# A change to a kernel

A Trainium2 kernel in raw Bass. Each change is traced through the code before it is run; then its result is given, and at the end why.

## The inputs

From the reference program:

~~~python
D_MODEL = 1024
BATCH = 1
SEQ = 256
DEPTH = 1
DA_HEADS = 8
DA_HEAD_DIM = 64
DA_V_DIM = 2 * DA_HEAD_DIM
DA_QK_W = DA_HEADS * 2 * DA_HEAD_DIM
DA_V_W = DA_HEADS * DA_V_DIM
Q_BLOCK = 128
DIL_PAIRS = ((128, 1), (512, 4), (2048, 16))
DIL_HEADS_PER_GROUP = 4
DIL_HEADS = DIL_HEADS_PER_GROUP * len(DIL_PAIRS)
DIL_HEAD_DIM = 64
DIL_W = DIL_HEADS * DIL_HEAD_DIM
DIL_OUT_W = DIL_HEADS_PER_GROUP * DIL_HEAD_DIM
N_BRANCH = 2
IN_COLS = 2 * DA_QK_W + DA_V_W + 3 * DIL_W + N_BRANCH * D_MODEL
ROPE_THETA = 500000.0
ROT_DIM = 16
D_FF = 2816
EPS = 1e-6
NEG = -1e30
N_META = 16
D_HY = 512
HY_GROUPS = 8
HY_SHORT = 3
HY_EMB = 33
HY_BANDS = (HY_EMB - 1) // 2
HY_FFN = 64
HY_TARGET = 1e-2
HY_DECAY_HI = 0.3
HY_DECAY_LO = 1.5
D_RG = 1024
RG_HEADS = 8
RG_HEAD_DIM = D_RG // RG_HEADS
RG_CONV = 4
RG_C = 8.0
PEER_HEADS = 8
N_KEYS = 128
N_EXPERTS = N_KEYS * N_KEYS
D_KEY = 256
D_HALF = D_KEY // 2
PEER_TOPK = 16
PEER_CHUNK = 16
D_IN = 3 * D_HY + 2 * D_RG + 2 * D_MODEL
def setup_inputs(seed=0):
    out = dict(first_inputs(seed))
    for name, value in second_inputs(seed + 1).items():
        if name != "x":
            out[name + "_2"] = value
    return out
def setup_inputs(seed=0):
    import zlib
    import numpy as np
    out = dict(_drawn_inputs(seed))
    spreads = {}
    factors = {'g_final_2': 8.287,
     'g_mix_2': 2.815,
     'b_gate_2': 7.675,
     'hy_conv_b_2': 2.895,
     'hy_b1_2': 2.889,
     'hy_freq_2': 8.0,
     'rg_gate_b_2': 27.47,
     'g_ffn_2': 30.728,
     'rg_conv_b_2': 6.03}
    for name, (base, spread) in spreads.items():
        noise = np.random.default_rng([zlib.crc32(name.encode()), seed]).standard_normal(out[name].shape)
        drawn = base * np.exp(spread * noise) if base else spread * noise
        out[name] = __import__('jax').numpy.asarray(drawn.astype(out[name].dtype))
    for name, factor in factors.items():
        out[name] = (out[name] * factor).astype(out[name].dtype)
    return out
~~~

## The kernel

This version passes the check below. Parts that the changes do not touch are left out, as marked.

~~~python
import math
from contextlib import ExitStack
import numpy as np
import concourse.bass as bass
from concourse import mybir
F32 = mybir.dt.float32
F32R = mybir.dt.float32r
I32 = mybir.dt.int32
U32 = mybir.dt.uint32
BF16 = mybir.dt.bfloat16
ALU = mybir.AluOpType
ACT = mybir.ActivationFunctionType
# ... lines 13 to 47 left out
SIX = ("ffn1", "qk", "va", "vd", "ffn2", "rgx", "hyena", "wq")
FIVE = ("rgg", "gl", "rgout", "out2")
STAGES = [
    ("ffn1", 3 * FT), ("qk", 28), ("va", KT), ("vd", KT), ("gates", 16), ("proj_b", 2), ("proj_a", 8),
    ("out1", 8), ("ffn2", 3 * FT), ("rgx", 8), ("hyena", 12), ("rggate", 4), ("rgg", 8), ("gl", 16),
    ("hyout", 4), ("rgout", 8), ("out2", 8), ("wq", 16), ("experts", 2 * NK),
]
START, N_CHUNKS = {}, 0
for _name, _n in STAGES:
    START[_name] = N_CHUNKS
    N_CHUNKS += _n
def _split_plan():
    by, hi, lo, before, slot = [], [], [], [], []
# ... lines 61 to 112 left out
def build(nc, x_d, meta_d, pos_d, stream_d, cols_d, w1_d, w2_d, w3_d, zt_d, decay_d, dft_d, idft_d, mask_d, sq_d, keys_d, out_d):
    with ExitStack() as ctx:
# ... lines 115 to 122 left out
        ring = sb("ring", [P, NS, CW])
# ... lines 124 to 270 left out
        chunk_done = sem("chunk_done")
        hi_ready = sem("hi_ready")
        lo_pool, lo_dve = sem("lo_pool"), sem("lo_dve")
# ... lines 274 to 424 left out
        def _(pool):
# ... lines 426 to 455 left out
            for n in range(EARLY):
                lo(START["rgx"] + n)
            pool.wait_ge(early_lo, KT)
            run(START["rgx"] + EARLY, START["rggate"] - START["rgx"] - EARLY)
# ... lines 460 to 477 left out
        def _(act_e):
# ... lines 479 to 517 left out
            def hi_to(c):
                for n in range(todo[0], c + 1):
                    if BY[n]:
                        hi(n)
                todo[0] = c + 1
# ... lines 523 to 529 left out
            for k in range(KT):
# ... lines 531 to 533 left out
                if k == KT // 2 - 1:
                    hi_to(0)
            hi_to(2)
            for k in range(KT):
                if k == KT // 2:
                    hi_to(3)
                squared_in(0, k, real(x, k))
            hi_to(4)
            root(0, T)
            A(spare, eps_full, ACT.Silu)
            hi_to(5)
            def ffn(f, base):
# ... lines 546 to 554 left out
                hi_to(base + 7)
# ... lines 556 to 586 left out
            hi_to(START["qk"] + 2)
            token_roots(0, START["ffn1"])
            hi_to(START["qk"] + 3)
# ... lines 590 to 592 left out
            hi_to(START["qk"] + 4)
            root(2, T)
            hi_to(START["qk"] + 5)
# ... lines 596 to 601 left out
            for n in range(28):
                hi_to(START["qk"] + n + 5)
                between(n)
            hi_to(START["vd"] + 4)
# ... lines 606 to 609 left out
            hi_to(START["gates"] + 2)
# ... lines 611 to 618 left out
                for c in range(2):
                    for q in range(2):
                        A(da_p[:, hd % 2, 2 * c + q, :], ps[:, 2 * (hd % 2) + c, q * T:(q + 1) * T], ACT.Exp,
                          bias=small[:, 48 + 8 * (hd % 2) + 2 * c + q:49 + 8 * (hd % 2) + 2 * c + q],
                          accum_out=small[:, 80 + 8 * (hd % 2) + 2 * c + q:81 + 8 * (hd % 2) + 2 * c + q]).then_inc(da_exp, 1)
            da_exps(0)
            for hd in range(DA_H):
                if hd + 1 < DA_H:
                    da_exps(hd + 1)
                hi_to(START["gates"] + hd + 3)
                act_e.wait_ge(da_turned, hd + 1)
                if hd >= 2:
                    act_e.wait_ge(da_out, hd - 1)
                A(da_at[:, hd % 2, :], ps[:, 6, :], ACT.Copy).then_inc(da_tcopied, 1)
            def dl_exps(j):
                act_e.wait_ge(dl_nbias, 2 * (j + 1))
                o = 98 + 10 * (j % 2)
                for q in range(2):
                    A(dl_p[j % 2][:, :, q, :], dl_p[j % 2][:, :, q, :], ACT.Exp, bias=small[:, o + q:o + 1 + q],
                      accum_out=small[:, o + 6 + q:o + 7 + q]).then_inc(dl_exp, 1)
            def dl_copy(j):
                act_e.wait_ge(dl_turned, j + 1)
                if j >= 2:
                    act_e.wait_ge(dl_out, j // 2)
                A(dl_pt[j % 2][:, :, :, :].rearrange("p a b c -> p a (b c)"), ps[:, 3 * (j % 2):3 * (j % 2) + 3, :], ACT.Copy).then_inc(dl_tcopied, 1)
            act_e.wait_ge(da_out, DA_H)
            A(ot[:, DA_H - 1, :], ps[:, 7, 0:T], ACT.Copy).then_inc(ot_ready, 1)
            for pair in range(DIL_H // 2):
                for j in (2 * pair, 2 * pair + 1):
                    dl_exps(j)
                    hi_to(START["gates"] + DA_H + 3 + j + pair)
                for j in (2 * pair, 2 * pair + 1):
                    hi_to(min(START["gates"] + DA_H + 5 + j + pair, START["proj_b"] - 1))
                    dl_copy(j)
                if pair == 0:
                    act_e.wait_ge(dl_scores, 2)
                    for hd in range(DA_H):
                        act_e.wait_ge(ot_ready, hd + 1)
                        A(merged[:, hd, :], ot[:, hd, :], ACT.Square).then_inc(sub_sq, 1)
                    act_e.wait_ge(dl_out, 1)
                    A(odt[:, 0, :], ps[:, 7, 0:T], ACT.Copy).then_inc(od_ready, 1)
            act_e.wait_ge(sub_var, 1)
            A(sub_root_t, sub_root_t, ACT.Sqrt).then_inc(sub_std, 1)
            for hd in range(DA_H):
                act_e.wait_ge(oa_ready, hd + 1)
                A(oa_parts[:, 0, hd, :], oa[:, hd, :], ACT.Copy).then_inc(oa_hi, 1)
            hi_to(START["proj_a"] + 2)
            act_e.wait_ge(gate_copied, 13)
            A(sg[:, 0:13, :], sg[:, 0:13, :], ACT.Sigmoid).then_inc(sg_ready, 1)
            act_e.wait_ge(gate_copied, 2 * KT)
            A(sg[:, 13:16, :], sg[:, 13:16, :], ACT.Sigmoid).then_inc(sg_ready, 1)
            for n in range(KT):
                hi_to(START["proj_a"] + n + 3)
                act_e.wait_ge(merged_ready, n + 1)
                A(merged_parts[:, 0, n, :], mix_bank(n), ACT.Copy).then_inc(merged_hi, 1)
            for n in range(KT):
                hi_to(START["out1"] + n + 4)
                if n == KT - 2:
                    sqrt_table()
                act_e.wait_ge(chunk_done, START["out1"] + n + 1)
                squared_in(3, n, out1_bank(n))
                if n == KT - 1:
                    root(3, T)
                A(h[:, n, 0:T], out1_bank(n), ACT.Copy, scale=col("g_post_mix", n)).then_inc(gy_ready, 1)
            for k in range(KT):
                act_e.wait_ge(x_ready, KT + k + 1)
                scaled_hi(4, k, "g_pre_ffn2")
            hi_to(START["ffn2"] + 4)
            root(4, T)
            ffn(1, START["ffn2"])
            sqrt_table()
            hi_to(START["rgx"] + 2)
            token_roots(1, START["ffn2"])
            hi_to(START["rgx"] + 3)
            act_e.wait_ge(loaded_small, 16 * N_SMALL)
            for k in range(KT):
                act_e.wait_ge(x_ready, 2 * KT + k + 1)
                A(early_rgx[0][:, k, :], x[:, k, :], ACT.Copy, scale=col(NORMS[6], k)).then_inc(early_hi, 1)
                squared_in(6, k, x[:, k, :], L)
            hi_to(START["rgx"] + 4)
            root(6, L)
            hi_to(START["rgx"] + 5)
            input_hi(0, L)
            for n in range(RT):
                if n < EARLY:
                    act_e.wait_ge(early_scaled, n + 1)
                else:
                    act_e.wait_ge(chunk_done, START["rgx"] + n + 1)
                for d in range(2):
                    A(xc[d][:, n, :], in2_bank(n)[:, 0 if d == 0 else NM:L], ACT.Identity, scale=col("rg_conv_w_2", 4 * d * RT + n), bias=col("rg_conv_b_2", d * RT + n)).then_inc(rg_tap, 1)
                hi_to(START["rgx"] + n + 5)
            for n in range(12):
                part = (2, 1, 0)[n // 4] * HYT + n % 4
                act_e.wait_ge(chunk_done, START["hyena"] + n + 1)
                A(hu[:, n, :], in2_bank(RT + n)[:, 0:L], ACT.Identity, scale=col("hy_conv_w_2", 12 + part), bias=col("hy_conv_b_2", part)).then_inc(hy_tap, 1)
                hi_to(min(START["hyena"] + n + 5, START["rggate"] - 1))
            for d in range(2):
                for g in range(2):
                    for t in range(RT):
                        n = (2 * d + g) * RT + t
                        if t < RT - 1:
                            act_e.wait_ge(rg_gated, (2 * d + g) * (RT - 1) + t + 1)
                        else:
                            act_e.wait_ge(chunk_done, START["rggate"] + 2 * d + g + 1)
                        gate = side_bank(n)[:, 0:L if d == 0 else T]
                        A(r_g[d][:, t, :] if g == 0 else gate, gate, ACT.Sigmoid, bias=col("rg_gate_b_2", n)).then_inc(rg_sig, 1)
                    if d == 0 and g == 0:
                        for n in range(3):
                            act_e.wait_ge(vt_turned, n + 1)
                            A(vt(n)[0:LT[n][1], :], ps[0:LT[n][1], n, :], ACT.Copy).then_inc(vt_ready, 1)
                    hi_to(START["rgg"] + 1 + 2 * d + g)
            def rgg_copy(n):
                act_e.wait_ge(chunk_done, START["rgg"] + n + 1)
                A(gg[:, n, :], side_bank(n)[:, 0:T], ACT.Copy).then_inc(rgg_copied, 1)
                hi_to(START["rgg"] + n + 4)
            act_e.wait_ge(sp_ready, 2)
            for d in range(2):
                act_e.wait_ge(rg_sig, (2 * d + 1) * RT)
                for t in range(RT):
                    A(m_g[d][:, t, :], r_g[d][:, t, :], ACT.Tanh, scale=small[:, 160 + 8 * d + t:161 + 8 * d + t]).then_inc(rg_tanh, 1)
                rgg_copy(d)
            act_e.wait_ge(rg_tanh, 2 * RT)
            for d in range(2):
                for t in range(RT):
                    A(r_g[d][:, t, :], r_g[d][:, t, :], ACT.Exp, scale=small[:, 176 + 8 * d + t:177 + 8 * d + t]).then_inc(decay_ready, 1)
                rgg_copy(2 + d)
                act_e.wait_ge(decay_ready, (d + 1) * RT)
                act_e.wait_ge(ix_ready, (d + 1) * RT)
                A(xc[d][:, :, :], r_g[d][:, :, :], ACT.Square).then_inc(rg_square, 1)
            rgg_copy(4)
            for d in range(2):
                act_e.wait_ge(rg_den, d + 1)
                A(m_g[d][:, :, :], m_g[d][:, :, :], ACT.Sqrt).then_inc(rg_sqrt, 1)
                rgg_copy(5 + d)
            rgg_copy(7)
            act_e.wait_ge(rgg_copied, RT)
            A(gg[:, :, :], gg[:, :, :], ACT.Gelu_apprx_tanh).then_inc(gg_gelu, 1)
            for n in range(16):
                act_e.wait_ge(chunk_done, START["gl"] + n + 1)
                if n == 4:
                    act_e.wait_ge(conv_out, HYT)
                A(sgl[:, n, :], side_bank(n)[:, 0:T], ACT.Sigmoid, bias=col("b_gate_2", n)).then_inc(gl_sig, 1)
                if n < 12:
                    hi_to(START["gl"] + n + 4)
                elif n == 12:
                    act_e.wait_ge(rg_ready, 1)
                    A(gg_parts[:, 0, :, :], gg[:, :, :], ACT.Copy).then_inc(gg_hi, 1)
            hi_to(START["rgout"] + 3)
            for n in range(KT):
                hi_to(START["rgout"] + n + 3)
                act_e.wait_ge(merged2_ready, n + 1)
                A(merged2_parts[:, 0, n, :], side_bank(n)[:, 0:T], ACT.Copy).then_inc(merged2_hi, 1)
            for k in range(KT):
                hi_to(START["out2"] + k + 3)
                if k == KT - 1:
                    hi_to(START["wq"] + 3)
                    sqrt_table()
                act_e.wait_ge(x_ready, 3 * KT + k + 1)
                squared_in(7, k, real(x, k))
            act_e.dma_start(keys, keys_d).then_inc(loaded_keys, 16)
            root(7, T)
            input_hi(KT)
            hi_to(START["wq"] + 4)
            def scores_out(g):
                for t in range(2):
                    act_e.wait_ge(sc_out, 2 * g + t + 1)
                    A(sc[:, t, 4 * g:4 * g + 4, :].rearrange("p a b -> p (a b)"), ps[:, 2 * t + g % 2, :], ACT.Copy).then_inc(sc_copied, 1)
            for n in range(16):
                act_e.wait_ge(chunk_done, START["wq"] + n + 1)
                A(pq[:, n, :], wq_bank(n)[:, 0:T], ACT.Copy).then_inc(pq_copied, 1)
                if n and n % 4 == 0:
                    scores_out(n // 4 - 1)
                if n == 0:
                    hi_to(START["wq"] + 5)
                elif n > 2:
                    hi_to(START["wq"] + n + 3)
# ... lines 795 to 872 left out
        def _(dve):
# ... lines 874 to 1194 left out
            def scale_early(n):
                dve.wait_ge(chunk_done, START["rgx"] + n + 1)
# ... lines 1197 to 1537 left out
        def _(pe):
# ... lines 1539 to 1870 left out
            opening(START["rgx"], [in2_bank(m)[:, 0:L] for m in range(4)], (True,) * 4, lambda k: (early_rgx[0][:, k, :], early_rgx[1][:, k, :]),
                    early_hi, early_lo, 0, 6, (0, 0, KT, KT), L, KT + 1, KT + 6)
            for n in range(4, RT):
                if n >= 6:
                    pe.wait_ge(rg_conv, n - 5)
                tile(START["rgx"] + n, in2_bank(n)[:, 0:L], h_all, (h_lo, 3 * KT) if n == EARLY else None).then_inc(chunk_done, 1)
# ... lines 1877 to 2186 left out
~~~

## The check

Each version is built for the chip and then run in the instruction-level simulator with its race detector on. The run must end, and the outputs must be finite and agree with the reference within bounds. A version can fail by a data race, a semaphore race, a deadlock, NaN or inf, wrong values, a read of memory that it has not written, or a refusal by the build. The simulator fills memory that was never written with NaN and refuses most reads of bytes that still belong to an earlier tile.

## Change 1, to the kernel above

~~~diff
--- before.py
+++ after.py
@@ -699,6 +699,7 @@
             root(6, L)
             hi_to(START["rgx"] + 5)
             input_hi(0, L)
+            hi_to(START["rgx"] + 6)
             for n in range(RT):
                 if n < EARLY:
                     act_e.wait_ge(early_scaled, n + 1)
~~~

### Trace

1. The diff has one hunk. On the ScalarE queue, `hi_to(START["rgx"] + 6)` is added between `input_hi(0, L)` and `for n in range(RT)`. It touches `todo[0]`, the raw weight slot in `ring`, the split slot of chunk rgx+6 and `hi_ready`. No shape, bank, or buffer declaration changes.

2. What the new call issues. `hi_to(c)` runs `for n in range(todo[0], c + 1)` and calls `hi(n)` where `BY[n]` is true. The line before `input_hi` is `hi_to(START["rgx"] + 5)`, so `todo[0]` is rgx+6 on arrival. The new call therefore issues at most `hi(rgx+6)` and leaves `todo[0]` at rgx+7.

3. The later calls. The loop ends each trip with `hi_to(START["rgx"] + n + 5)`. At n=0 this asks for rgx+5, an empty range before and after the change. At n=1 it asks for rgx+6: formerly one split, now an empty range. `todo[0] = c + 1` is assigned unconditionally, so does an empty call rewind it?

4. It does. At n=0, c is rgx+5, the loop over range(rgx+7, rgx+6) is empty, and then `todo[0] = c + 1` sets `todo[0]` to rgx+6. At n=1 the call `hi_to(rgx+6)` runs range(rgx+6, rgx+7) and issues `hi(rgx+6)` a second time, if `BY[rgx+6]` is true. Step 3 was wrong to call that trip empty.

5. Does the passing code ever rewind? At n=0 it has `todo[0]` = rgx+6 and sets rgx+6 again, so nothing moves. After n=1 of the new version `todo[0]` is rgx+7 as before, and n=2 issues rgx+7 normally. The whole effect is thus one duplicate split of chunk rgx+6, on the condition that ScalarE owns it. `BY` comes from the left-out `_split_plan`, so ownership is not printed.

6. Effects of a duplicate. The first `hi(rgx+6)` sits before the taps. Its slot is held by an earlier chunk; the lookahead of `SIX` suggests rgx+0, whose `opening` inputs `early_hi` are already issued by ScalarE, so the first copy should complete without needing `rg_tap`. The second copy sits after the taps of n=0 and n=1 and increments `hi_ready` again, if that is how `hi` signals. The body of `hi` is left out.

7. Count consequence. From rgx+6 on, `hi_ready` would be one above the planned count. The low-part engines wait on planned counts, so their waits for later chunks pass one split early. For chunk rgx+7 the planned count is reached by the duplicate itself. A consumer can then read the high part of rgx+7 while `hi(rgx+7)`, issued only at n=2 after `chunk_done` rgx+3, is still to run or in flight. That is an unordered read against a write.

8. The duplicate also rewrites a split slot and rereads the raw slot of rgx+6. After the first increment the low-part engine may read that high part, and once both halves are split the loader may refill the raw slot. Neither is ordered against the second copy: the consumers' waits were met by the first increment. The rewrite holds the same bytes unless the raw slot was refilled, but a race detector sees the overlap regardless of the bytes. The lower part on Pool, `run(START["rgx"] + EARLY, ...)`, proceeds on its own queue and nothing printed holds it for the taps.

9. Could it be a hang instead? PE for n=6 waits on `rg_conv` 1, which follows the taps of n=0. The first copy needs only earlier chunks, and the taps follow it. An extra increment loosens waits rather than blocking them. A hang does not follow from printed lines.

10. Other neighbours. `A(xc[d][:, n, :], ...)` reads PSUM banks and does not touch the ring. `early_scaled` and `chunk_done` waits remain in place. No operand is new in kind, so a build refusal is not suggested.

11. Weighing. The rewind of `todo[0]` at n=0 is certain. The duplicate split follows if `BY[rgx+6]` is true. It would be met first as a rewrite of a slot that other engines are reading under an already satisfied count, with wrong values behind it. If ScalarE does not own rgx+6, the hunk does nothing and the version passes. The hunk's placement suggests a real split, so the forecast is a data race.

Verdict before the run: it fails with a data race (chance of passing: 30 in 100).

### Result

The version failed with a data race.

~~~text
RaceCondition: Single-core race (core 0)
READ(ring) without proper synchronization with prior op WRITE(ring_lo_52) which is Pool instruction #179, but this READ is only synchronized with Pool instructions through #176.
Prior Instruction I-494 :  PL TensorTensor wait:S[hi_ready]>=R[Pool_tmp_491] out=[dt.float32r@ring_lo_52_set:[[6144, 128], [1, 1024]]] in=[dt.float32@ring_set:[[6144, 128], [1, 1024]], dt.float32@more_hi_50_set:[[3072, 128], [1, 1024]]] op=AluOpType.subtract  update:S[lo_pool]++1
Current Instruction I-1640 : ACT Activation wait:S[chunk_done]>=211 out=[dt.float32r@more_hi_50_set:[[3072, 128], [1, 1024]]] in=[dt.float32@ring_set:[[6144, 128], [1, 1024]], 0, 1, 0] func=ActivationFunctionType.Copy  update:S[hi_ready]++1
~~~

## Trying a fix

Steps 4 and 8 found it. The current ScalarE Copy is the second `hi(rgx+6)`, rewriting `more_hi_50`; `chunk_done>=211` is rgx+0, chunk 210. The prior Pool subtract, #179, likely computes chunk 216's low part from that slot and `ring`; ScalarE is ordered only through #176.

~~~diff
--- before.py
+++ after.py
@@ -520,5 +520,5 @@
                     if BY[n]:
                         hi(n)
-                todo[0] = c + 1
+                todo[0] = max(todo[0], c + 1)
             def input_hi(ready, w=T):
                 for k in range(KT):
~~~

With `max`, the n=0 call for rgx+5 leaves `todo[0]` at rgx+7, so the n=1 call is empty and chunk 216 is split once; `hi_ready` returns to its planned count. The early split stays. Its new risk is waiting before the taps, but its slot needs only rgx+0, whose early inputs are already issued, and the failing run got past it. The other printed `hi_to` calls never step back, so their order is unchanged. Chance of passing: 94 in 100.

The patched version passed the check.

The pass confirms that one split of chunk 216 ends the race; the patched version was not run on a chip. It cures the fault and gives up nothing of the early split. The cause omits the pair reported: ScalarE's read of `ring` against Pool's write of `ring_lo_52`. "Its slot needs only rgx+0" guesses at the left-out `hi`, and "never step back" rests on the unprinted `DIL_H`: with more than four heads, the `min(...)` calls would step back. With four, no other printed place shows the slip.

## Why change 1 failed

The trace and the try have the duplicate split right; what remains is the pair. Pool's subtract does not merely read the raw slot: it puts the low part over the `ring` bytes that ScalarE's Copy takes as input. A second Copy needs an order after that write, and nothing gives it one. The rule is from the message: a read needs ordering after the earlier write.

Before the change each chunk was split once, and Pool's subtract waits on `hi_ready`, so the sole Copy had read the slot before Pool wrote it.

A chip could be harmed, though neither version was run on one: no wait orders the pair, and a copy made after Pool's write puts a rounded residual where PE expects the high part. The Trainium skill's page "Trainium Architecture — The Big Picture" likewise calls unsynced concurrent access to the same memory a real hazard.

The trace in hindsight. The forecast was right. Step 4 decided it: the empty call rewinds `todo[0]`. It corrects step 3's "now an empty range" for n=1.

Step 8 is false in "The rewrite holds the same bytes unless the raw slot was refilled": Pool's low part is written over `ring`, so the second copy can read a residual with no refill. Its "once both halves are split the loader may refill the raw slot" is false for the same reason: the low part lies in that slot, so a refill must also wait until PE has read it. Step 8 looks to the rewritten high slot and a refill by the loader, and step 11 to the rewritten slot; the pair reported is the raw-slot read against Pool's write.

Steps 5 to 7 rested on the left-out `_split_plan` and `hi`. The message settles that ScalarE makes such a copy and that it increments `hi_ready`. Step 7's surplus count is a likely second fault, not reported; the patched version lacks it, since each chunk is split once.

To carry over. When a call is added to a helper that advances a shared cursor, run the next calls with smaller arguments: an unconditional `todo[0] = c + 1` can move the cursor back and issue work twice. Then check whether another engine rewrites the source in place between the two copies.
